# A change to a kernel

A Trainium2 kernel in Tile for eight cores. Each change is traced through the code before it is run; then its result is given, and at the end why.

## The inputs

From the reference program:

~~~python
D_MODEL = 1024
BATCH = 1
SEQ = 256
DEPTH = 1
A_HEADS = 4
A_DK = 128
A_DV = 128
A_W = A_HEADS * A_DK
A_CONV = 4
A_CHUNK = 64
B_CH = 512
B_KERNEL = 31
C_QHEADS = 8
C_KVHEADS = 2
C_HD = 64
C_QW = C_QHEADS * C_HD
C_KW = C_KVHEADS * C_HD
C_WINDOW = 128
REL_BUCKETS = 32
REL_MAX_DIST = 128
N_BRANCH = 3
N_EXPERTS = 32
TOP_K = 4
D_EXPERT = 1024
SWIGLU_LIMIT = 7.0
SWIGLU_ALPHA = 1.702
LN_EPS = 1e-5
RMS_EPS = 1e-6
DEEPNORM_ALPHA = (2 * DEPTH) ** 0.25
DEEPNORM_BETA = (8 * DEPTH) ** -0.25
IN_SPLITS = (A_W, A_W, A_W, A_W, A_HEADS, A_HEADS, 2 * B_CH, C_QW, C_KW, C_KW, N_BRANCH * D_MODEL)
N_IN = sum(IN_SPLITS)
kernel_name = "hybrid_deltanet_conformer_swa_moe"
F32 = jnp.float32
_drawn_inputs = setup_float32
def setup_float32(seed: int = 0) -> dict:
    key = jax.random.key(0)
    ks = jax.random.split(key, 32)
    L, D, E, F = DEPTH, D_MODEL, N_EXPERTS, D_EXPERT
    nrm = lambda i, shape, scale: jax.random.normal(ks[i], shape, F32) * scale
    a_log = jnp.log(jax.random.uniform(ks[5], (L, A_HEADS), F32, 1.0, 16.0))
    dt = jnp.exp(jax.random.uniform(ks[6], (L, A_HEADS), F32, math.log(1e-3), math.log(1e-1)))
    a_dt_bias = dt + jnp.log(-jnp.expm1(-dt))
    return {
        "x": nrm(0, (BATCH, SEQ, D), 1.0),
        "ln_in_g": 1.0 + nrm(1, (D,), 0.02),
        "ln_in_b": nrm(2, (D,), 0.02),
        "rel_bias": nrm(3, (REL_BUCKETS, C_QHEADS), 0.5),
        "w_in": nrm(4, (L, D, N_IN), D ** -0.5),
        "a_conv_w": nrm(7, (L, A_CONV, 3 * A_W), A_CONV ** -0.5),
        "a_log": a_log,
        "a_dt_bias": a_dt_bias,
        "a_norm_g": 1.0 + nrm(8, (L, A_DV), 0.02),
        "w_a_out": nrm(9, (L, A_W, D), A_W ** -0.5 * DEEPNORM_BETA),
        "b_dw_w": nrm(10, (L, B_KERNEL, B_CH), B_KERNEL ** -0.5),
        "b_dw_b": nrm(11, (L, B_CH), 0.02),
        "b_ln_g": 1.0 + nrm(12, (L, B_CH), 0.02),
        "b_ln_b": nrm(13, (L, B_CH), 0.02),
        "w_b_out": nrm(14, (L, B_CH, D), B_CH ** -0.5 * DEEPNORM_BETA),
        "c_sinks": nrm(15, (L, C_QHEADS), 1.0),
        "w_c_out": nrm(16, (L, C_QW, D), C_QW ** -0.5 * DEEPNORM_BETA),
        "w_out": nrm(17, (L, D, D), D ** -0.5 * DEEPNORM_BETA),
        "ln1_g": 1.0 + nrm(18, (L, D), 0.02),
        "ln1_b": nrm(19, (L, D), 0.02),
        "w_router": nrm(20, (L, D, E), D ** -0.5),
        "b_router": nrm(21, (L, E), 0.01),
        "w1": nrm(22, (L, E, D, 2 * F), D ** -0.5),
        "b1": nrm(23, (L, E, 2 * F), 0.02),
        "w2": nrm(24, (L, E, F, D), F ** -0.5 * DEEPNORM_BETA),
        "b2": nrm(25, (L, E, D), 0.02),
        "ln2_g": 1.0 + nrm(26, (L, D), 0.02),
        "ln2_b": nrm(27, (L, D), 0.02),
    }
def setup_float32(seed=0):
    import zlib
    import numpy as np
    out = dict(_drawn_inputs(seed))
    spreads = {}
    factors = {'rel_bias': 2.75,
     'a_log': 5.309,
     'a_norm_g': 21.361,
     'b_dw_b': 3.35,
     'b_ln_g': 18.666,
     'b_ln_b': 20.588,
     'c_sinks': 8.0,
     'b_router': 6.251,
     'b1': 8.0,
     'b2': 6.452,
     'ln2_g': 7.861,
     'ln2_b': 8.728}
    for name, (base, spread) in spreads.items():
        noise = np.random.default_rng([zlib.crc32(name.encode()), seed]).standard_normal(out[name].shape)
        drawn = base * np.exp(spread * noise) if base else spread * noise
        out[name] = __import__('jax').numpy.asarray(drawn.astype(out[name].dtype))
    for name, factor in factors.items():
        out[name] = (out[name] * factor).astype(out[name].dtype)
    return out
def setup_inputs():
    return {k: jnp.asarray(v).astype(jnp.bfloat16) for k, v in setup_float32(0).items()}
~~~

## The kernel

This version passes the check below. Parts that the changes do not touch are left out, as marked.

~~~python
import math
from contextlib import ExitStack
import numpy as np
import concourse.bass as bass
import concourse.tile as tile
from concourse import mybir
BF = mybir.dt.bfloat16
F32 = mybir.dt.float32
AF = mybir.ActivationFunctionType
ALU = mybir.AluOpType
AX = mybir.AxisListType
E8 = ("core_a", "core_b", "hbm")
GROUPS = [list(range(8))]
ALPHA = 2.0 ** 0.25
NEG = -1.0e30
BIG = 1.0e4
def input_shard_spec():
    return {
        "rel_bias": (None, E8),
        "a_log": (None, ("core_a", "core_b")),
        "a_dt_bias": (None, ("core_a", "core_b")),
        "a_norm_g": (None, "hbm"),
# ... lines 23 to 35 left out
def _constants():
# ... lines 37 to 42 left out
    mT = np.where((i[:, None] <= i[None, :]) & same, 0.0, -BIG)
    bq = (i[:, None] % 32 == i[None, :] % 32) / 1024.0
    cmbm = np.zeros((128, 4))
    cmbm[np.arange(32), np.arange(32) % 4] = 1.0 / 512
    early = np.concatenate([lcum, btot, mN, mT], 1).astype(np.float32)
    late = np.concatenate([bq, cmbm, np.tile(np.arange(128)[None, :], (128, 1)), (i[:, None] < i[None, :]) * 1.0], 1).astype(np.float32)
# ... lines 49 to 62 left out
def kernel(tc, ins, outs):
    nc = tc.nc
    V, S, G, T, Y = nc.vector, nc.scalar, nc.gpsimd, nc.tensor, nc.sync
# ... lines 66 to 72 left out
    scr = nc.dram_tensor("bias_scratch", [128 * 384], F32)
# ... lines 74 to 77 left out
    with es:
        wp = es.enter_context(tc.sbuf_pool(name="wp", bufs=1))
        pp = es.enter_context(tc.sbuf_pool(name="pp", bufs=1))
        NCH = 7
        w1, w2 = ins["w1"], ins["w2"]
        pieces = []
        def after(inst, name):
            tc.add_manual_dep(inst.ins, name, mybir.DependencyInfo(
                mybir.DependencyClass.Sync, mybir.DependencyReason.DATA), reason="kernel order")
        def wdma(dst, src):
            inst = Y.dma_start(out=dst, in_=src)
            depth = 4 if len(pieces) < 28 or len(pieces) > 52 else 3
            if len(pieces) >= depth:
                after(inst, pieces[-depth].ins.name)
            pieces.append(inst)
            return inst
# ... lines 94 to 110 left out
            return wt
        ident = pp.tile([128, 128], F32, name="ident")
        rankb = pp.tile([128, 128], BF, name="rankb")
        identb = pp.tile([128, 128], BF, name="identb")
        onesb = pp.tile([128, 128], BF, name="onesb")
        late = pp.tile([128, 388], F32, name="late")
        bq, cmbm, iota = late[:, 0:128], late[:, 128:132], late[:, 132:260]
        cc1 = pp.tile([128, 4], F32, name="cc1")
        mhalf = cc1[:, 0:2]
        one1 = cc1[:, 2:3]
        h1o = pp.tile([128, 256], F32, name="h1o")
        g2b = pp.tile([128, 256], BF, name="g2b")
        b2b = pp.tile([128, 256], BF, name="b2b")
        b1T = pp.tile([128, 64], F32, name="b1T")
        b2r = pp.tile([4, 1024], BF, name="b2r")
        hc = pp.tile([128, 8, 256], BF, name="hc")
        cmall = pp.tile([128, 2, 4], BF, name="cmall")
        mp = es.enter_context(ExitStack())
        ps = mp.enter_context(tc.psum_pool(name="ps", bufs=1))
        def psum(shape, dt=F32, tag="pj", bufs=None, name="pst"):
            bufs = bufs or {"pj": 2, "a": 3, "q": 1, "b": 1, "c": 1}[tag]
            return ps.tile(shape, dt, tag=tag, bufs=bufs, name=name)
        ml = mp.enter_context(tc.sbuf_pool(name="ml", bufs=1))
        m1 = mp.enter_context(ExitStack())
        m = m1.enter_context(tc.sbuf_pool(name="mix", bufs=1))
        m0 = ExitStack()
        st1 = m0.enter_context(tc.sbuf_pool(name="st1", bufs=1))
        wrm = pp.tile([128, 512], BF, name="wrm")
        onesf = ml.tile([128, 128], F32, name="onesf")
        G.memset(onesf[:], 1.0 / 1024)
        wcen = ml.tile([128, 8, 33], F32, name="wcen")
        G.memset(wcen[:, :, 32:33], 1.0 / 1024)
        V.memset(onesb[:], 1.0)
        V.memset(wrm[:], 0.0)
        V.memset(cc1[:, 0:2], -0.5)
        V.memset(cc1[:, 2:3], 1.0)
        V.memset(cc1[:, 3:4], 1e-5)
        xt = st1.tile([128, 2, 1024], BF, name="xt")
        xsrc = ins["x"][0].rearrange("(j p) d -> p j d", p=128)
        Y.dma_start(out=xt[:, 0], in_=xsrc[:, 0])
        S.dma_start(out=ident[:], in_=idtab[:, :])
        Y.dma_start(out=xt[:, 1], in_=xsrc[:, 1])
        lrow = m.tile([16, 128], BF, name="lrow")
        S.dma_start(out=lrow[0:8, :], in_=ins["ln_in_g"].rearrange("(k p) -> k p", p=128))
        S.dma_start(out=lrow[8:16, :], in_=ins["ln_in_b"].rearrange("(k p) -> k p", p=128))
        w_in = ins["w_in"][0]
        def wload(eng, t, off, width):
            eng.dma_start(out=t, in_=w_in[:, bass.ds(off, width)].rearrange("(k p) c -> p k c", p=128))
        wab = m.tile([128, 8, 2], BF, name="wab")
        wk = m.tile([128, 8, 128], BF, name="wk")
        wq = m.tile([128, 8, 128], BF, name="wq")
        wv = m.tile([128, 8, 128], BF, name="wv")
        wz = m.tile([128, 8, 64], BF, name="wz")
        wglu = m.tile([128, 8, 128], BF, name="wglu")
        wc = m.tile([128, 8, 192], BF, name="wc")
        wg = m.tile([128, 3, 8, 128], BF, name="wg")
        ear = m.tile([128, 512], F32, name="ear")
        lcum, btot, mN, mT = ear[:, 0:128], ear[:, 128:256], ear[:, 256:384], ear[:, 384:512]
        crow = m.tile([43, 128], BF, name="crow")
        sc2 = m.tile([128, 3], BF, name="sc2")
        rb = m.tile([33, 1], BF, name="rb")
        G.memset(rb[:], 1.0)
        oht = m.tile([33, 384], F32, name="oht")
        cw = ins["a_conv_w"][0]
        G.dma_start(out=crow[0:8, :], in_=cw.rearrange("t (g c) -> g t c", c=512)[0:2, :, bass.ds(hd * 128, 128)])
        G.dma_start(out=crow[8:12, 0:64], in_=cw[:, bass.ds(pid * 64 + 1024, 64)])
        G.dma_start(out=crow[8:12, 64:128], in_=cw[:, bass.ds(oth * 64 + 1024, 64)])
        G.dma_start(out=crow[12:43, 0:64], in_=ins["b_dw_w"][0])
        G.dma_start(out=crow[12:43, 64:128], in_=ins["b_dw_w"][0])
        G.dma_start(out=sc2[:, 0:1], in_=ins["a_log"][:, :].to_broadcast([128, 1]))
        G.dma_start(out=sc2[:, 1:2], in_=ins["a_dt_bias"][:, :].to_broadcast([128, 1]))
        for r in range(2):
            wload(Y, wab[:, :, r:r + 1], hd + 2048 + 4 * r, 1)
        G.dma_start(out=rb[0:32, :], in_=ins["rel_bias"][:, :])
        G.dma_start(out=oht[:], in_=ohtab[:, :])
        brow = m.tile([128, 4, 64], BF, name="brow")
# ... lines 187 to 204 left out
        wo3 = m.tile([128, 3, 8, 128], BF, name="wo3")
        for b, nm in ((1, "w_b_out"), (2, "w_c_out"), (0, "w_a_out")):
            Y.dma_start(out=wo3[0:64, b], in_=ins[nm][0].rearrange("(r p) c -> p r c", p=64))
        land1 = ml.tile([128, 8, 64], BF, name="land1")
        wout = ml.tile([128, 8, 1024], BF, name="wout")
        def quarter_row(eng, dst, src):
            eng.dma_start(
                out=dst,
                in_=bass.AP(tensor=src[0:1024].tensor, offset=src[0:1024].offset, ap=[[256, 4], [0, 32], [1, 256]]))
        wrb = ml.tile([128, 8, 32], BF, name="wrb")
        Y.dma_start(out=wrb[:], in_=ins["w_router"][0].rearrange("(k p) e -> p k e", p=128))
        brb = ml.tile([32, 32], BF, name="brb")
        Y.dma_start(out=brb[:], in_=ins["b_router"][:, :].to_broadcast([32, 32]))
        rows2 = ml.tile([80, 128], BF, name="rows2")
# ... lines 219 to 222 left out
        gb1 = ml.tile([128, 2, 256], BF, name="gb1")
        quarter_row(Y, gb1[:, 0], ins["ln1_g"][0])
        quarter_row(Y, gb1[:, 1], ins["ln1_b"][0])
        ring = {}
        for i in range(NCH):
            slots.append(wp.tile([128, 4096], BF, name="wt%d" % i))
# ... lines 229 to 234 left out
        def warm(n, ptile, behind=None):
            for _ in range(n):
                w = T.matmul(ptile, lhsT=onesb[:], rhs=wrm[:], start=True, stop=True)
                if behind is not None:
                    after(w, behind)
        def powm(dst, src):
            G.tensor_tensor(dst, src, mhalf[:, 0:src.shape[-1]], ALU.pow)
        pwm = psum([128, 512], tag="q")
# ... lines 243 to 245 left out
        lcol = m.tile([128, 16], F32, name="lcol")
        V.tensor_copy(lcol[:], pt[:])
        gin, bin_ = lcol[:, 0:8], lcol[:, 8:16]
        st = st1.tile([128, 2, 2, 6], F32, name="st")
        mv = st1.tile([128, 2, 4], F32, name="mv")
        xh = st1.tile([128, 2, 1024], F32, name="xh")
        for j in range(2):
# ... lines 253 to 260 left out
            else:
                for h in range(2):
                    hs = slice(h * 512, (h + 1) * 512)
                    if h == 0:
                        V.tensor_scalar(xh[:, j, hs], xt[:, j, hs], mv[:, j, 0:1], mv[:, j, 3:4], ALU.subtract, ALU.mult)
                    else:
                        xh_last = S.activation(xh[:, j, hs], xt[:, j, hs], AF.Identity, bias=mv[:, j, 2:3],
                                               scale=mv[:, j, 3:4]).ins.name
        hhi = m.tile([128, 8, 256], BF, name="hhi")
        hlo = m.tile([128, 8, 256], BF, name="hlo")
        tags = ("a", "b", "a", "c", "a", "b", "a", "c")
        pjk = psum([128, 256])
        for k in range(8):
# ... lines 274 to 277 left out
            hf = m.tile([128, 256], F32, tag="hf", bufs=3, name="hf")
# ... lines 279 to 282 left out
            sub_eng = V if k in (4, 7) else G
            sub = sub_eng.tensor_tensor(hlo[:, k], hf[:], hhi[:, k], ALU.subtract)
            if sub_eng is G:
                hl_last, hl_inst = sub.ins.name, sub.ins
            T.matmul(pjk[:], lhsT=wk[:, k], rhs=hhi[:, k], start=(k == 0), stop=False)
            if k > 0:
                T.matmul(pjk[:], lhsT=wk[:, k - 1], rhs=hlo[:, k - 1], start=False, stop=False)
        T.matmul(pjk[:], lhsT=wk[:, 7], rhs=hlo[:, 7], start=False, stop=True)
        m0.close()
        mb = m1.enter_context(tc.sbuf_pool(name="mb", bufs=1, reuse_waits="tile"))
        pt = psum([128, 43], BF)
        T.transpose(pt[:], crow[:], identb[0:43, 0:43])
        colv = m.tile([128, 43], F32, name="colv")
        after(V.tensor_copy(colv[:, 0:12], pt[:, 0:12]), xh_last)
        after(V.tensor_scalar(colv[:, 12:43], pt[:, 12:43], 0.5, None, ALU.mult), xh_last)
        dgs = {}
        for i in (1, 0, 2):
            dg = m.tile([128, 4, 128], BF, name="dg%d" % i)
# ... lines 301 to 303 left out
            if i != 1:
                after(bld, hl_last)
        idd = m.tile([128, 64], F32, name="idd")
        V.tensor_add(idd[:], ident[:, 0:64], ident[:, 64:128])
        dwd = m.tile([128, 31, 64], BF, name="dwd")
        bld = G.tensor_tensor(dwd[:], idd[:, None, :].to_broadcast([128, 31, 64]),
                        colv[:, 12:43].unsqueeze(2).to_broadcast([128, 31, 64]), ALU.mult)
        after(bld, hl_last)
        def proj(dst, w, lo=True, behind=None):
            n = 2 if lo else 1
            for i in range(n):
                for k in range(8):
                    mi = T.matmul(dst, lhsT=w[:, k], rhs=(hhi, hlo)[i][:, k],
                                  start=(i == 0 and k == 0), stop=(i == n - 1 and k == 7))
                    if behind is not None and k == 0:
                        after(mi, behind)
        bsa = m.tile([32, 128], F32, name="bsa")
        allA = mb.tile([128, 8, 256], BF, name="allA")
        allB = mb.tile([128, 8, 256], BF, name="allB")
        allC = mb.tile([64, 8, 256], BF, name="allC")
# ... lines 324 to 328 left out
        def xsend(dst, src, pattern="R p f -> S p R f", **kw):
            sm = sems.pop()
            inc = cc.remote_dma_broadcast_einops(dst, src, remote_sem=sm, repeat=pattern, **kw)
            cc.wait_inc(sm, inc, acquire=[dst])
        scf = m.tile([128, 4], F32, name="scf")
        after(V.tensor_copy(scf[:, 0:2], sc2[:, 0:2]), hl_last)
        dtb, sink, ealog = scf[:, 1:2], scf[:, 2:3], scf[:, 3:4]
        S.activation(ealog, scf[:, 0:1], AF.Exp)
# ... lines 337 to 342 left out
        tiny = lambda nm: m.tile([128, 2], F32, name=nm)[:]
# ... lines 344 to 349 left out
        def tanh(dst, src, scale):
            after(S.activation(dst, src, AF.Tanh, scale=scale), lnin)
        V.scalar_tensor_tensor(t0, t0, 0.0, t1, ALU.max, ALU.add)
        V.tensor_scalar(gg, t0, ealog, -1.0, ALU.mult, ALU.mult)
# ... lines 354 to 363 left out
        S.activation(eg, gcum, AF.Exp)
        V.tensor_tensor(t1, pg[:, 1], gcum, ALU.subtract)
        S.activation(ekd, t1, AF.Exp)
        gbc = m.tile([128, 2, 128], F32, name="gbc")
# ... lines 368 to 371 left out
        egf = m.tile([128, 256], F32, name="egf")
        S.activation(egf[:], pgf[:].rearrange("p b c -> p (b c)"), AF.Exp)
        dec = m.tile([128, 2, 128], F32, name="dec")
        decT = m.tile([128, 2, 128], F32, name="decT")
        for j in range(2):
            V.scalar_tensor_tensor(dec[:, j], pgf[:, j], gcum[:, j:j + 1], mN, ALU.subtract, ALU.max)
            V.scalar_tensor_tensor(decT[:, j], pgf[:, j], gcum[:, j:j + 1], mT, ALU.subtract, ALU.min)
        S.activation(dec[:], dec[:], AF.Exp, scale=-1.0)
        S.activation(decT[:], decT[:], AF.Exp)
        def split_pad(name, src):
            t = m.tile([128, 2, 264], BF, name=name)
            G.memset(t[:, :, 0:4], 0.0)
            S.activation(t[:, 0, 4:260], src, AF.Identity)
            V.tensor_tensor(t[:, 1, 4:260], src, t[:, 0, 4:260], ALU.subtract)
            return t
        def qk_head(w, dg, name, tag, pj=None):
# ... lines 388 to 396 left out
            th = m.tile([128, 256], F32, tag="th", bufs=2, name="th")
            tanh(th[:], pc[:], 0.5)
            kh = m.tile([128, 256], BF, name=name)
            V.scalar_tensor_tensor(kh[:], th[:], 1.0, pc[:], ALU.add, ALU.mult)
            sq = m.tile([128, 256], BF, tag="sq", bufs=2, name="sq")
# ... lines 402 to 408 left out
        V.reciprocal(r2k, ske)
        powm(rk_, ske)
        V.scalar_tensor_tensor(c1, beta, -1.0, r2k, ALU.mult, ALU.mult)
        V.tensor_mul(c2, c1, eg)
# ... lines 413 to 416 left out
        Pm = m.tile([128, 2, 128], BF, tag="Pm", bufs=2, name="Pm")
        for j in range(2):
            V.scalar_tensor_tensor(Pm[:, j], pk[:, j], c1[:, j:j + 1], dec[:, j], ALU.mult, ALU.mult)
        with tc.high_priority():
# ... lines 421 to 423 left out
            Pt = m.tile([128, 2, 128], BF, tag="Pt", bufs=2, name="Pt")
            S.activation(Pt[:], ptp[:], AF.Identity)
            Qb = m.tile([128, 2, 128], BF, tag="Qb", bufs=2, name="Qb")
# ... lines 427 to 441 left out
        thv = m.tile([128, 2, 128], F32, name="thv")
        tanh(thv[:], pcv_[:], 0.5)
        v2 = m.tile([128, 2, 128], F32, name="v2")
        V.scalar_tensor_tensor(v2[:], thv[:], 1.0, pcv_[:], ALU.add, ALU.mult)
        with tc.high_priority():
            for it in range(5):
# ... lines 448 to 453 left out
                Pm = m.tile([128, 2, 128], BF, tag="Pm", bufs=2, name="Pm")
                S.activation(Pm[:], pp2[:, 0], AF.Identity)
                if it < 4:
                    Pt = m.tile([128, 2, 128], BF, tag="Pt", bufs=2, name="Pt")
# ... lines 458 to 461 left out
                Qn = m.tile([128, 2, 128], BF, tag="Qb", bufs=2, name="Qb")
# ... lines 463 to 466 left out
        gs = m.tile([64, 256], F32, name="gs")
        hb2 = m.tile([64, 256], F32, name="hb2")
        tanh(gs[:], pgl[64:128, :], 0.5)
        V.scalar_tensor_tensor(hb2[:], gs[:], 1.0, pgl[0:64, :], ALU.add, ALU.mult)
        hbp = m.tile([128, 288], BF, name="hbp")
        G.memset(hbp[:, 0:30], 0.0)
        S.activation(hbp[0:64, 30:286], hb2[:], AF.Identity)
        V.tensor_tensor(hbp[64:128, 30:286], hb2[:], hbp[0:64, 30:286], ALU.subtract)
        pcb = psum([128, 2, 64], tag="b")
        for j in range(2):
            for i in range(31):
                mi = T.matmul(pcb[:, j], lhsT=hbp[:, i + j * 128:i + j * 128 + 128], rhs=dwd[:, i], start=(i == 0), stop=False)
                if i == 0:
                    after(mi, pk_last)
            T.matmul(pcb[:, j], lhsT=onesb[0:1, :], rhs=brow[0:1, 3], start=False, stop=True)
        cbs = m.tile([128, 4, 64], F32, name="cbs")
        S.activation(cbs[:, 0:2], pcb[:], AF.Identity)
        S.activation(cbs[:, 2:4], pcb[:], AF.Square)
        bst = m.tile([128, 4], F32, name="bst")
# ... lines 486 to 488 left out
        bss = m.tile([4, 128], F32, name="bss")
        V.tensor_copy(bss[:], pbt[:])
        xsend(bsa[:], bss[:], "R p f -> S (R p) f")
        rbb = m.tile([33, 128], F32, name="rbb")
        bld = V.tensor_copy(rbb[:], rb[:, 0:1].to_broadcast([33, 128]))
        after(bld, hl_last)
        pb = psum([128, 384], tag="pj")
        after(T.matmul(pb[:], lhsT=rbb[:], rhs=oht[:], start=True, stop=True), pk_last)
        ext = m.tile([128, 384], F32, name="ext")
        S.activation(ext[:], pb[:], AF.Identity)
        G.dma_start(out=scr[:].rearrange("(p c) -> p c", c=384), in_=ext[:])
        biast = m.tile([128, 256], F32, name="biast")
# ... lines 501 to 506 left out
        qkT = m.tile([128, 2, 128], BF, name="qkT")
        V.tensor_mul(qkT[:], pqk[:], decT[:])
        qdT = m.tile([128, 256], BF, name="qdT")
# ... lines 510 to 513 left out
        kdt = m.tile([128, 2, 128], BF, name="kdt")
        kbt = m.tile([128, 2, 128], BF, name="kbt")
# ... lines 516 to 519 left out
        vhl = m.tile([128, 2, 2, 128], BF, name="vhl")
        for j in range(2):
            S.activation(vhl[:, 0, j], v2[:, j], AF.Identity, scale=c3[:, j:j + 1])
            V.scalar_tensor_tensor(vhl[:, 1, j], v2[:, j], c3[:, j:j + 1], vhl[:, 0, j], ALU.mult, ALU.subtract)
        pw = psum([128, 2, 128], tag="a")
        for j in range(2):
            T.matmul(pw[:, j], lhsT=kbt[:, j], rhs=Qb[:, j], start=True, stop=True)
        wT = m.tile([128, 256], BF, name="wT")
        S.activation(wT[:], pw[:].rearrange("p a b -> p (a b)"), AF.Identity)
        after(V.tensor_copy(scf[:, 2:3], sc2[:, 2:3]), hl_last)
        pcq = psum([128, 256])
        proj(pcq[:], wc[:, :, 0:128], lo=False)
        cqk = m.tile([64, 2, 256], BF, name="cqk")
        S.activation(cqk[:, 0], pcq[0:64], AF.Identity, scale=0.125)
# ... lines 534 to 539 left out
        cv = m.tile([128, 2, 64], BF, name="cv")
# ... lines 541 to 544 left out
        sc = m.tile([128, 384], F32, name="sc")
        V.tensor_tensor(sc[:, 0:128], psc[:, 0:128], biast[:, 128:256], ALU.add)
        V.tensor_tensor(sc[:, 128:384], psc[:, 128:384], biast[:], ALU.add)
        cs = m.tile([128, 10], F32, name="cs")
# ... lines 549 to 551 left out
        prb = m.tile([128, 384], BF, name="prb")
# ... lines 553 to 560 left out
        prT = m.tile([128, 384], BF, name="prT")
        S.activation(prT[:], ppt[:], AF.Identity)
        poc = psum([128, 2, 64], tag="c")
        T.matmul(poc[:, 0], lhsT=prT[:, 0:128], rhs=cv[:, 0], start=True, stop=True)
        T.matmul(poc[:, 1], lhsT=prT[:, 128:256], rhs=cv[:, 0], start=True, stop=False)
        T.matmul(poc[:, 1], lhsT=prT[:, 256:384], rhs=cv[:, 1], start=False, stop=True)
        ocb = m.tile([128, 2, 64], BF, name="ocb")
        for j in range(2):
# ... lines 569 to 572 left out
        payC = m.tile([64, 256], BF, name="payC")
# ... lines 574 to 580 left out
        zt = m.tile([128, 2, 64], F32, name="zt")
        zg = m.tile([128, 2, 64], F32, name="zg")
        ngh = m.tile([128, 64], F32, name="ngh")
        after(V.tensor_scalar(ngh[:], brow[:, 2], 0.5, None, ALU.mult), hl_last)
        tanh(zt[:], pz[:], 0.5)
        V.scalar_tensor_tensor(zg[:], zt[:], 1.0, pz[:], ALU.add, ALU.mult)
        G.tensor_mul(zg[:], zg[:], ngh[:, None, :].to_broadcast([128, 2, 64]))
        Sf = m.tile([128, 128], F32, name="Sf")
        Sb = None
        vn = m.tile([128, 2, 2, 128], BF, name="vn")
        payss = [m.tile([128, 128], BF, name="pays%d" % i) for i in range(2)]
        payA = m.tile([128, 256], BF, name="payA")
        pos = []
        with tc.high_priority():
            for n in range(4):
# ... lines 596 to 598 left out
                pvn = psum([128, 128], tag="a")
                T.matmul(pvn[rs, :], lhsT=Qb[rs, j, rs], rhs=vhl[rs, 0, j], start=True, stop=False)
                T.matmul(pvn[rs, :], lhsT=Qb[rs, j, rs], rhs=vhl[rs, 1, j], start=False, stop=(n == 0))
                if n > 0:
                    T.matmul(pvn[rs, :], lhsT=wT[:, ts_], rhs=Sb[:], start=False, stop=True)
                S.activation(vn[rs, 0, j], pvn[rs, :], AF.Identity)
                V.tensor_tensor(vn[rs, 1, j], pvn[rs, :], vn[rs, 0, j], ALU.subtract)
                Sp = Sb
                if n < 3:
                    pS = psum([128, 128], tag="a")
                    T.matmul(pS[:], lhsT=kdt[rs, j], rhs=vn[rs, 0, j], start=True, stop=True)
                    Sb = m.tile([128, 128], BF, tag="Sbr", bufs=2, name="Sbr")
# ... lines 611 to 618 left out
                if b == 0:
                    po = psum([128, 128], tag=("q", "pj")[j])
                    pos.append(po)
                T.matmul(po[rs, :], lhsT=qkT[rs, j, rs], rhs=vn[rs, 0, j], start=True, stop=False)
                T.matmul(po[rs, :], lhsT=qkT[rs, j, rs], rhs=vn[rs, 1, j], start=False, stop=(n == 0))
                if n > 0:
                    scan_last = T.matmul(po[rs, :], lhsT=qdT[:, ts_], rhs=Sp[:], start=False, stop=True).ins.name
        with tc.high_priority():
            for j in range(2):
                osq = m.tile([128, 128], F32, tag="osq", bufs=2, name="osq")
                ssq, osc = ssqs[j], oscs[j]
                S.activation(osq[:], pos[j][:], AF.Square, accum_out=ssq[:, 0:1])
                V.scalar_tensor_tensor(ssq[:, 1:2], ssq[:, 0:1], 1.0 / 128, qe[:, j:j + 1], ALU.mult, ALU.add)
                powm(osc[:, 0:1], ssq[:, 1:2])
                on = m.tile([128, 64], F32, tag="on", bufs=2, name="on")
                V.scalar_tensor_tensor(on[:], pos[j][:, 0:64], osc[:, 0:1], zg[:, j], ALU.mult, ALU.mult)
                pays = payss[j]
                S.activation(pays[:, 0:64], on[:], AF.Identity)
                V.tensor_tensor(pays[:, 64:128], on[:], pays[:, 0:64], ALU.subtract)
                ppa = psum([128, 128], BF, tag="a")
                pay_last = T.transpose(ppa[:], pays[:], identb[:]).ins.name
# ... lines 640 to 644 left out
        bm = m.tile([128, 12], F32, name="bm")
        V.tensor_copy(bm[:, 0:4], pbs[:])
        V.tensor_mul(bm[:, 4:6], bm[:, 0:2], bm[:, 0:2])
        V.tensor_tensor(bm[:, 4:6], bm[:, 2:4], bm[:, 4:6], ALU.subtract)
        V.tensor_scalar(bm[:, 4:6], bm[:, 4:6], 0.0, 1e-5, ALU.max, ALU.add)
        powm(bm[:, 6:8], bm[:, 4:6])
        bn = m.tile([128, 2, 64], F32, name="bn")
        for j in range(2):
            V.tensor_scalar(bn[:, j], cbs[:, j], bm[:, j:j + 1], bm[:, 6 + j:7 + j], ALU.subtract, ALU.mult)
        G.tensor_mul(bn[:], bn[:], brow[:, 0][:, None, :].to_broadcast([128, 2, 64]))
        G.tensor_add(bn[:], bn[:], brow[:, 1][:, None, :].to_broadcast([128, 2, 64]))
        bt_ = m.tile([128, 2, 64], F32, name="bt_")
        S.activation(bt_[:], bn[:], AF.Tanh, scale=0.5)
        V.scalar_tensor_tensor(bn[:], bt_[:], 1.0, bn[:], ALU.add, ALU.mult)
        payb = m.tile([128, 2, 128], BF, name="payb")
        S.activation(payb[:, :, 0:64], bn[:], AF.Identity, scale=0.5)
        V.scalar_tensor_tensor(payb[:, :, 64:128], bn[:], 0.5, payb[:, :, 0:64], ALU.mult, ALU.subtract)
        ppb = psum([128, 256], BF, tag="b")
        for j in range(2):
            T.transpose(ppb[:, j * 128:(j + 1) * 128], payb[:, j], identb[:])
        payB = m.tile([128, 256], BF, name="payB")
# ... lines 666 to 670 left out
        gat = m.tile([128, 3, 256], F32, name="gat")
        pgt = psum([128, 2, 256])
        proj(pgt[:, 0], wg[:, 0], lo=False, behind=scan_last)
        proj(pgt[:, 1], wg[:, 2], lo=False, behind=scan_last)
        tanh(gat[:, 0:3:2], pgt[:], 0.5)
        V.tensor_scalar(gat[:, 0:3:2], gat[:, 0:3:2], 1.0, 0.5, ALU.add, ALU.mult)
        pgt = psum([128, 256])
        proj(pgt[:], wg[:, 1], lo=False, behind=pay_last)
        tanh(gat[:, 1], pgt[:], 0.5)
        V.tensor_scalar(gat[:, 1], gat[:, 1], 1.0, 0.5, ALU.add, ALU.mult)
        quarter_row(Y, g2b[:], ins["ln2_g"][0])
        quarter_row(Y, b2b[:], ins["ln2_b"][0])
        mine = bass.ds(V.partition_id() * 32, 32)
        h0s = ml.tile([128, 8, 32], F32, name="h0s")
# ... lines 685 to 693 left out
        lc1 = ml.tile([128, 2, 8], F32, name="lc1")
# ... lines 695 to 697 left out
        wsh = ml.tile([128, 8, 32], F32, name="wsh")
        V.tensor_tensor(wsh[:], wrb[:], wide(lc1[:, 1]), ALU.mult)
        wsum = ml.tile([128, 2, 32], F32, name="wsum")
        cb = ml.tile([32, 32], F32, name="cb")
        mxa = m.tile([128, 3, 256], F32, name="mxa")
# ... lines 703 to 709 left out
        py = psum([128, 256], tag="b")
# ... lines 711 to 715 left out
        mxf = m.tile([128, 8, 32], F32, name="mxf")
        mm = ml.tile([128, 8, 2, 32], BF, name="mm")
# ... lines 718 to 723 left out
        for h in range(2):
            ss = slice(4 * h, 4 * h + 4)
            mm_last = V.tensor_tensor(mm[:, ss, 1], mxf[:, ss], mm[:, ss, 0], ALU.subtract).ins.name
        m1.close()
        st2 = mp.enter_context(tc.sbuf_pool(name="st2", bufs=1, reuse_waits="tile"))
# ... lines 729 to 739 left out
        V.tensor_reduce(wsum[:, 1], over_e(wsh[:]), AX.X, ALU.add)
        after(T.matmul(pu[:], lhsT=onesf[:], rhs=wsum[:], start=True, stop=True), ya_last)
        after(V.tensor_tensor(wcen[:, :, 0:32], wcen[:, :, 0:32], pu[:, 0][:, None, :].to_broadcast([128, 8, 32]),
                              ALU.subtract), mm_last)
        V.scalar_tensor_tensor(cb[:], pu[0:32, 1], 1024.0, brb[:], ALU.mult, ALU.add)
        pwm = psum([128, 512], tag="c")
        warm(6, pwm[:], ya_last)
        r1 = st2.tile([128, 8, 32], F32, name="r1")
        r1a = st2.tile([128, 8, 32], F32, name="r1a")
        sq1 = st2.tile([128, 8, 32], F32, name="sq1")
        pr = psum([128, 33], tag="b")
        pq = psum([128, 1], tag="q")
        ph = psum([128, 256], tag="c")
        for h in range(2):
            hs = slice(4 * h, 4 * h + 4)
            pz = psum([128, 4, 64], tag="a")
            for k in range(4):
                for r in range(8):
                    pz_last = T.matmul(pz[:, k], lhsT=wout[:, r, (4 * h + k) * 128:(4 * h + k + 1) * 128],
                                       rhs=land1[:, r], start=(r == 0), stop=(r == 7)).ins.name
            V.tensor_tensor(r1a[:, hs], pz[:, :, 0:32], h0s[:, hs], ALU.add)
            V.tensor_tensor(r1[:, hs], pz[:, :, 32:64], r1a[:, hs], ALU.add)
            S.activation(sq1[:, hs], r1[:, hs], AF.Square)
        for h in range(2):
            ks = range(4 * h, 4 * h + 4)
            for q in range(4):
                qs = slice(q * 32, (q + 1) * 32)
                lo = 32 if q else 0
                for k in ks:
                    mi = T.matmul(pr[qs, lo:33], lhsT=r1[:, k], rhs=wcen[:, k, lo:33], start=(k == 0), stop=(k == 7))
                    if h == 0:
                        after(mi, pz_last)
            for q in range(4):
                for k in ks:
                    pq_last = T.matmul(pq[q * 32:(q + 1) * 32], lhsT=sq1[:, k], rhs=onesf[:, 0:1], start=(k == 0),
                                       stop=(k == 7)).ins.name
        for k in range(8):
            q, hh = divmod(k, 2)
            tr = T.transpose(ph[q * 32:(q + 1) * 32, hh * 128:(hh + 1) * 128], r1[:, k], ident[:])
            after(tr, pq_last)
            ph_last = tr.ins.name
        cst = st2.tile([128, 4], F32, name="cst")
        mu, rstd = cst[:, 2:3], cst[:, 3:4]
        V.tensor_copy(mu, pr[:, 32:33])
        V.tensor_mul(cst[:, 0:1], mu, mu)
        V.scalar_tensor_tensor(cst[:, 1:2], pq[:], 1e-5, cst[:, 0:1], ALU.add, ALU.subtract)
        powm(rstd, cst[:, 1:2])
        hg = st2.tile([128, 256], F32, name="hg")
        V.scalar_tensor_tensor(hg[:], ph[:], mu, gb1[:, 0], ALU.subtract, ALU.mult)
        lg = st2.tile([32, 32], F32, name="lg")
        V.scalar_tensor_tensor(lg[:], pr[0:32, 0:32], rstd[0:32], cb[:], ALU.mult, ALU.add)
        t8 = st2.tile([32, 12], F32, name="t8")
        V.max(t8[:, 0:8], lg[:])
        neg = V.tensor_scalar(t8[:, 8:9], t8[:, 0:1], -1.0, None, ALU.mult).ins.name
        ex = st2.tile([32, 32], F32, name="ex")
        S.activation(ex[:], lg[:], AF.Exp, bias=t8[:, 8:9])
        pay = st2.tile([128, 256], BF, name="pay")
        after(V.scalar_tensor_tensor(pay[:], hg[:], rstd, gb1[:, 1], ALU.mult, ALU.add), neg)
        V.scalar_tensor_tensor(ex[:], lg[:], t8[:, 3:4], ex[:], ALU.is_ge, ALU.mult, accum_out=t8[:, 9:10])
        cmo = st2.tile([32, 32], BF, name="cmo")
        V.reciprocal(t8[:, 10:11], t8[:, 9:10])
        cmo_ins = V.tensor_scalar(cmo[:], ex[:], t8[:, 10:11], None, ALU.mult).ins.name
        sm = sems.pop()
        inc = cc.remote_dma_broadcast_einops(cmall[:], cmo[:], remote_sem=sm,
                                             rearrange="R (j a) (S e) -> S (R a) j e", sizes={"a": 16})
        cc.wait_inc(sm, inc, acquire=[cmall[:]])
        xsend(hc[:], pay[:], "R (i a) d -> S (R a) i d", sizes={"a": 16})
        after(V.scalar_tensor_tensor(h1o[:], hg[:], rstd, gb1[:, 1], ALU.mult, ALU.add), cmo_ins)
        x2.close()
        mp.close()
        ep = es.enter_context(tc.sbuf_pool(name="exp", bufs=1, reuse_waits="tile"))
        ps2 = es.enter_context(tc.psum_pool(name="ps2", bufs=1))
        def psum2(shape, dt=F32, tag="ps", bufs=4, name="pst"):
            return ps2.tile(shape, dt, tag=tag, bufs=bufs, name=name)
        wp2 = es.enter_context(tc.sbuf_pool(name="wp2", bufs=1, reuse_waits="tile"))
        def refill(lo, hi):
            for i in order[lo:hi]:
                ring[i] = load_chunk(i)
        slots += [wp2.tile([128, 4096], BF, name="wt%d" % i) for i in range(NCH, 2 * NCH)]
        refill(NCH, 2 * NCH)
        land2 = ep.tile([128, 8, 256], BF, name="land2")
        fa = ep.tile([128, 8, 256], BF, name="fa")
        x3 = ExitStack()
        cc = x3.enter_context(tc.collective(
            replica_groups=GROUPS, shared_outs=[land2[:], fa[:]], sems=2))
        sems = list(cc.sems)
        acts = [ep.tile([128, 8, 128], BF, name="act%d" % e) for e in range(4)]
        for e in range(4):
            G.memset(acts[e][:], 0.0)
        acc = [psum2([128, 2, 256], tag="acc%d" % i, bufs=1, name="acc") for i in range(4)]
        warm(6, acc[0][:], ph_last)
        mk = ep.tile([128, 2, 4], BF, name="mk")
        V.tensor_scalar(mk[:], cmall[:], 0.0, None, ALU.is_gt)
        mkf = ep.tile([128, 2, 4], F32, name="mkf")
        V.tensor_scalar(mkf[:], cmall[:], 0.0, None, ALU.is_gt)
        cm = ep.tile([128, 2, 4], F32, name="cm")
        V.tensor_scalar(cm[:], cmall[:], 0.5, None, ALU.mult)
        cmh = ep.tile([128, 2, 4], BF, name="cmh")
        G.tensor_scalar(cmh[:], cmall[:], 0.5, None, ALU.mult)
        prk = psum2([128, 3, 4])
        T.matmul(prk[:, 0], lhsT=rankb[:], rhs=mk[:, 0], start=True, stop=True)
        T.matmul(prk[:, 1], lhsT=rankb[:], rhs=mk[:, 1], start=True, stop=False)
        T.matmul(prk[:, 1], lhsT=onesb[:], rhs=mk[:, 0], start=False, stop=True)
        T.matmul(prk[:, 2], lhsT=onesb[:], rhs=mk[:, 0], start=True, stop=False)
        prk_last = T.matmul(prk[:, 2], lhsT=onesb[:], rhs=mk[:, 1], start=False, stop=True).ins.name
        for i in range(4):
            after(T.matmul(acc[i][:], lhsT=wrm[:, 0:128], rhs=wrm[:], start=True, stop=False), prk_last)
        rk = ep.tile([128, 3, 4], F32, name="rk")
        V.tensor_copy(rk[:], prk[:])
        cnti = ep.tile([1, 5], mybir.dt.int32, name="cnti")
        cntf = ep.tile([1, 1], F32, name="cntf")
        ENG = [mybir.EngineType.PE, mybir.EngineType.Activation, mybir.EngineType.DVE, mybir.EngineType.Pool,
               mybir.EngineType.SP]
        why = "it counts tokens, of which there are 256"
        sels = [ep.tile([128, 2, 128], BF, name="sel%d" % e) for e in range(4)]
        def select(dst, e, ranks, behind=None):
            for j in range(2):
                mi = V.tensor_scalar(dst[:, j], iota, ranks[:, j, e:e + 1], mkf[:, j, e:e + 1], ALU.is_equal, ALU.mult)
                if behind is not None:
                    after(mi, behind)
            return mi.ins.name
        with tc.high_priority():
# ... lines 862 to 864 left out
            most = nc.values_load(cnti[:, 4:5], engines=ENG, min_val=0, max_val=256,
                                  skip_runtime_bounds_check_because=why)
        after(V.tensor_copy(cnti[:, 0:4], rk[0:1, 2]), sel_first)
        b2x = ep.tile([4, 1024], BF, name="b2x")
        after(V.tensor_scalar(b2x[:], b2r[:], 2.0, None, ALU.mult), sel_first)
        ffn = ep.tile([128, 4, 2, 256], BF, name="ffn")
        copied = []
        def gather_tokens(sel, cap, tag="xg", bufs=2):
            xg = ep.tile([128, 8, 128], BF, tag=tag, bufs=bufs, name="xg")
            for half in range(2):
                px = psum2([128, 4, 128])
                for kk in range(4):
                    k = half * 4 + kk
# ... lines 878 to 890 left out
        def scaled(e, sel, tag):
            sw = ep.tile([128, 2, 128], BF, name="sw%s" % tag)
            for j in range(2):
                G.tensor_scalar(sw[:, j], sel[:, j], cm[:, j, e:e + 1], None, ALU.mult)
            return sw
        def turned(sws_, tag):
            pst2 = psum2([128, len(sws_), 2, 128], BF)
            for i, sw in enumerate(sws_):
                for j in range(2):
                    T.transpose(pst2[:, i, j], sw[:, j], identb[:])
            swT = ep.tile([128, len(sws_), 2, 128], BF, name="swT%s" % tag)
            S.activation(swT[:], pst2[:], AF.Identity)
            return swT
        def up(e, xg, act, cap, middle=None):
            ch = [ring[i] for i in range(e * 6, e * 6 + 4)]
            w1k = [ch[k // 2][:, (k % 2) * 2048:(k % 2 + 1) * 2048] for k in range(8)]
            for q in range(2):
                gt = ep.tile([128, 4, 128], F32, tag="gt", bufs=2, name="gt")
                ln = ep.tile([128, 4, 128], F32, tag="ln", bufs=2, name="ln")
                for half, dst in ((0, gt), (1, ln)):
                    ph_ = psum2([128, 4, 128])
                    for f in range(4):
                        fb = half * 8 + q * 4 + f
# ... lines 914 to 920 left out
                sg_ = ep.tile([128, 4, 128], F32, tag="sg_", bufs=2, name="sg_")
# ... lines 922 to 927 left out
        def down(e, act, swT, last):
            ch = [ring[e * 6 + 4], ring[e * 6 + 5]]
            w2k = [ch[k // 4][:, (k % 4) * 1024:(k % 4 + 1) * 1024] for k in range(8)]
            yb = ep.tile([128, 4, 256], BF, tag="yb", bufs=2, name="yb")
            for h in range(2):
                hs = slice(h * 512, (h + 1) * 512)
                py = psum2([128, 2, 256])
                for f in range(8):
                    T.matmul(py[:], lhsT=act[:, f], rhs=w2k[f][:, hs], start=(f == 0), stop=(f == 7))
                S.activation(yb[:, 2 * h:2 * h + 2], py[:], AF.Identity)
            for h in range(2):
                for j in range(2):
                    T.matmul(acc[2 * j + h][:], lhsT=swT[:, j], rhs=yb[:, 2 * h:2 * h + 2],
                             start=False, stop=last)
        first = gather_tokens(sels[0], 128, "xg0", 1)
        for e in range(1, 4):
            select(sels[e], e, rk, copied[1])
        sws = [scaled(e, sels[e], e) for e in range(4)]
        def experts(cap, last):
            xgs, swTs = [first], []
            for e in range(4):
                def middle():
                    if e < 3:
                        xgs.append(gather_tokens(sels[e + 1], cap))
                    if e == 1:
                        swTs.append(turned(sws, "a"))
                        pct = psum2([4, 2, 128], BF)
                        for j in range(2):
                            T.transpose(pct[:, j], cmh[:, j], identb[:])
                        cmT = ep.tile([4, 2, 128], BF, name="cmT")
                        S.activation(cmT[:], pct[:], AF.Identity)
                        for h in range(2):
                            for j in range(2):
                                T.matmul(acc[2 * j + h][:], lhsT=cmT[:, j], rhs=b2x[:, h * 512:(h + 1) * 512],
                                         start=False, stop=False)
                up(e, xgs[e], acts[e], cap, middle)
                if e < 2:
                    refill(14 + 4 * e, 18 + 4 * e)
                if e > 0:
                    down(e - 1, acts[e - 1], swTs[0][:, e - 1], False)
                if e == 1:
                    refill(22, 24)
            down(3, acts[3], swTs[0][:, 3], last)
        def finish():
            for j in range(2):
                V.tensor_copy(ffn[:, 0:2, j], acc[2 * j][:])
                S.activation(ffn[:, 2:4, j], acc[2 * j + 1][:], AF.Identity)
# ... lines 975 to 978 left out
        with few.Else():
            pieces[:] = sent
            experts(128, False)
            with tc.If(most > 128):
                rk2 = ep.tile([128, 2, 4], F32, name="rk2")
                V.tensor_scalar(rk2[:], rk[:, 0:2], -128.0, None, ALU.add)
                for e in range(4):
                    cnt = nc.values_load(cnti[:, e:e + 1], engines=ENG, min_val=0, max_val=256,
                                         skip_runtime_bounds_check_because=why)
                    with tc.If(cnt > 128):
                        selx = ep.tile([128, 2, 128], BF, tag="selx", name="selx")
                        select(selx, e, rk2)
                        xgx = gather_tokens(selx, 128)
                        swx = turned([scaled(e, selx, "x")], "x")[:, 0]
                        actx = ep.tile([128, 8, 128], BF, tag="actx", name="actx")
                        pieces.clear()
                        for i in range(e * 6, e * 6 + 6):
                            ring[i] = load_chunk(i)
                        up(e, xgx, actx, 128)
                        down(e, actx, swx, False)
            for i in range(4):
                T.matmul(acc[i][:], lhsT=wrm[:, 0:128], rhs=wrm[:], start=False, stop=True)
            finish()
        rs2 = ep.tile([128, 256], F32, name="rs2")
        ffv = ffn[:].rearrange("p q j d -> p (q j) d")
        sm = sems.pop()
        inc = cc.remote_dma_broadcast_einops(land2[:], ffv, remote_sem=sm, rearrange="R (S a) i d -> S (i a) R d")
        cc.wait_inc(sm, inc, acquire=[land2[:]])
        prs2 = psum2([128, 256])
        for r in range(8):
            T.matmul(prs2[:], lhsT=identb[:], rhs=land2[:, r], start=(r == 0), stop=(r == 7))
        sm2 = ep.tile([128, 1], F32, name="sm2")
        V.scalar_tensor_tensor(rs2[:], h1o[:], ALPHA, prs2[:], ALU.mult, ALU.add, accum_out=sm2[:])
        fin = ep.tile([128, 256], F32, name="fin")
        a = ep.tile([128, 8], F32, name="lna2")
        sqt = ep.tile([128, 256], F32, name="lnsq2")
        S.activation(sqt[:], rs2[:], AF.Square, accum_out=a[:, 1:2])
        V.tensor_copy(a[:, 0:1], sm2[:])
        pst = psum2([128, 2])
        T.matmul(pst[:], lhsT=bq, rhs=a[:, 0:2], start=True, stop=True)
        V.tensor_copy(a[:, 2:4], pst[:])
        V.tensor_mul(a[:, 4:5], a[:, 2:3], a[:, 2:3])
        V.scalar_tensor_tensor(a[:, 5:6], a[:, 3:4], 1e-5, a[:, 4:5], ALU.add, ALU.subtract)
        powm(a[:, 6:7], a[:, 5:6])
        V.scalar_tensor_tensor(fin[:], rs2[:], a[:, 2:3], g2b[:], ALU.subtract, ALU.mult)
        fb_ = ep.tile([128, 256], BF, name="fb_")
        V.scalar_tensor_tensor(fb_[:], fin[:], a[:, 6:7], b2b[:], ALU.mult, ALU.add)
        xsend(fa[:], fb_[:])
        x3.close()
        for q in range(4):
            eng = (Y, S, Y, S)[q]
            eng.dma_start(out=out[0][:, q * 256:(q + 1) * 256].rearrange("(r p) d -> p r d", p=32),
                          in_=fa[q * 32:(q + 1) * 32])
~~~

## The check

Each version is built for the chip and then run in the instruction-level simulator with its race detector on. The run must end, and the outputs must be finite and agree with the reference within bounds. A version can fail by a data race, a semaphore race, a deadlock, NaN or inf, wrong values, a read of memory that it has not written, or a refusal by the build. The simulator fills memory that was never written with NaN and refuses most reads of bytes that still belong to an earlier tile. Tile gives a tile its slot at its first write; tiles of one tag take their slots in the order in which the code first writes them, while other ready work may be reordered; a deadlock over slots is found when the kernel is built.

## Change 1, to the kernel above

~~~diff
--- before.py
+++ after.py
@@ -145,6 +145,9 @@
         V.memset(cc1[:, 0:2], -0.5)
         V.memset(cc1[:, 2:3], 1.0)
         V.memset(cc1[:, 3:4], 1e-5)
+        epsc = pp.tile([128, 3], F32, name="epsc")
+        V.memset(epsc[:], 0.0)
+        V.memset(epsc[:, 1:2], 256e-5)
         xt = st1.tile([128, 2, 1024], BF, name="xt")
         xsrc = ins["x"][0].rearrange("(j p) d -> p j d", p=128)
         Y.dma_start(out=xt[:, 0], in_=xsrc[:, 0])
@@ -785,7 +788,6 @@
         V.scalar_tensor_tensor(cst[:, 1:2], pq[:], 1e-5, cst[:, 0:1], ALU.add, ALU.subtract)
         powm(rstd, cst[:, 1:2])
         hg = st2.tile([128, 256], F32, name="hg")
-        V.scalar_tensor_tensor(hg[:], ph[:], mu, gb1[:, 0], ALU.subtract, ALU.mult)
         lg = st2.tile([32, 32], F32, name="lg")
         V.scalar_tensor_tensor(lg[:], pr[0:32, 0:32], rstd[0:32], cb[:], ALU.mult, ALU.add)
         t8 = st2.tile([32, 12], F32, name="t8")
@@ -794,7 +796,7 @@
         ex = st2.tile([32, 32], F32, name="ex")
         S.activation(ex[:], lg[:], AF.Exp, bias=t8[:, 8:9])
         pay = st2.tile([128, 256], BF, name="pay")
-        after(V.scalar_tensor_tensor(pay[:], hg[:], rstd, gb1[:, 1], ALU.mult, ALU.add), neg)
+        after(V.scalar_tensor_tensor(hg[:], ph[:], mu, gb1[:, 0], ALU.subtract, ALU.mult), neg)
         V.scalar_tensor_tensor(ex[:], lg[:], t8[:, 3:4], ex[:], ALU.is_ge, ALU.mult, accum_out=t8[:, 9:10])
         cmo = st2.tile([32, 32], BF, name="cmo")
         V.reciprocal(t8[:, 10:11], t8[:, 9:10])
@@ -803,8 +805,11 @@
         inc = cc.remote_dma_broadcast_einops(cmall[:], cmo[:], remote_sem=sm,
                                              rearrange="R (j a) (S e) -> S (R a) j e", sizes={"a": 16})
         cc.wait_inc(sm, inc, acquire=[cmall[:]])
+        paid = V.scalar_tensor_tensor(pay[:], hg[:], rstd, gb1[:, 1], ALU.mult, ALU.add)
+        after(paid, cmo_ins)
+        pay_ins = paid.ins.name
         xsend(hc[:], pay[:], "R (i a) d -> S (R a) i d", sizes={"a": 16})
-        after(V.scalar_tensor_tensor(h1o[:], hg[:], rstd, gb1[:, 1], ALU.mult, ALU.add), cmo_ins)
+        after(V.scalar_tensor_tensor(h1o[:], hg[:], rstd, gb1[:, 1], ALU.mult, ALU.add), pay_ins)
         x2.close()
         mp.close()
         ep = es.enter_context(tc.sbuf_pool(name="exp", bufs=1, reuse_waits="tile"))
@@ -1014,13 +1019,14 @@
         sqt = ep.tile([128, 256], F32, name="lnsq2")
         S.activation(sqt[:], rs2[:], AF.Square, accum_out=a[:, 1:2])
         V.tensor_copy(a[:, 0:1], sm2[:])
-        pst = psum2([128, 2])
-        T.matmul(pst[:], lhsT=bq, rhs=a[:, 0:2], start=True, stop=True)
-        V.tensor_copy(a[:, 2:4], pst[:])
-        V.tensor_mul(a[:, 4:5], a[:, 2:3], a[:, 2:3])
-        V.scalar_tensor_tensor(a[:, 5:6], a[:, 3:4], 1e-5, a[:, 4:5], ALU.add, ALU.subtract)
+        V.tensor_scalar(a[:, 2:3], sm2[:], -1.0, None, ALU.mult)
+        pst = psum2([128, 3])
+        T.matmul(pst[:], lhsT=bq, rhs=epsc[:], start=True, stop=False)
+        T.matmul(pst[:], lhsT=bq, rhs=a[:, 0:3], start=False, stop=True)
+        V.tensor_copy(a[:, 3:4], pst[:, 0:1])
+        va = V.scalar_tensor_tensor(a[:, 5:6], pst[:, 2:3], a[:, 3:4], pst[:, 1:2], ALU.mult, ALU.add)
         powm(a[:, 6:7], a[:, 5:6])
-        V.scalar_tensor_tensor(fin[:], rs2[:], a[:, 2:3], g2b[:], ALU.subtract, ALU.mult)
+        after(V.scalar_tensor_tensor(fin[:], rs2[:], a[:, 3:4], g2b[:], ALU.subtract, ALU.mult), va.ins.name)
         fb_ = ep.tile([128, 256], BF, name="fb_")
         V.scalar_tensor_tensor(fb_[:], fin[:], a[:, 6:7], b2b[:], ALU.mult, ALU.add)
         xsend(fa[:], fb_[:])
~~~

### Trace

1. The diff, hunk by hunk.
 - Setup hunk: new `epsc` in pool `pp`, [128, 3] F32 in SBUF, memset to 0.0, then column 1 to 256e-5, both on `V`.
 - Router hunk, first part: the `hg` computation leaves its place before `lg`. It reads PSUM `ph`, `mu` and `gb1`.
 - Router hunk, second part: `hg` is issued where `pay` was, with `after(..., neg)`.
 - Router hunk, third part: `pay` moves behind the `cmall` send and its `wait_inc`, with `after(paid, cmo_ins)`. `h1o` now follows `pay_ins`.
 - Last-norm hunk: `a[:, 2:3]` becomes the negated `sm2`. `pst` grows to [128, 3] and is filled by a two-matmul group, `epsc` then `a[:, 0:3]`. Column 0 is copied to `a[:, 3:4]`. `a[:, 5:6]` is built directly from `pst` columns 2 and 1. `fin` subtracts `a[:, 3:4]` and is placed after `va`.

2. Setup: who writes `epsc` before it is read? `V.memset(epsc[:], 0.0)` covers all 128 x 3 elements, and the second memset overwrites column 1. Both run on `V` on overlapping bytes of one tile, so the write-after-write is tracked. The only reader is `T.matmul(pst[:], lhsT=bq, rhs=epsc[:], ...)`, ordered behind both. The growth is 12 bytes a partition before padding. It needs no total.

3. Router: does `hg` still precede its readers? `neg` comes from `t8[:, 8:9]`, which comes from `V.max(t8[:, 0:8], lg[:])`. `lg` needs `pr`, `rstd` and `cb`, none of which depends on `hg`. The new edge therefore runs lg, max, neg, hg with no way back. `hg` reads `ph`, complete after the eight transposes, and `mu` in `cst[:, 2:3]`. It is written in full before `pay` and `h1o` read it.

4. Can the moved `pay` make a cycle with the collective? `cmo` is computed from `ex` and `t8[:, 10:11]` alone. The first send moves `cmo` to `cmall` and needs no `pay`.
 - `paid` waits for `cmo_ins`, an instruction on the same engine that does not wait on `cmall`. No printed line makes any `V` instruction that feeds `cmo` wait on `paid`.
 - `sm = sems.pop()` for `cmall` still precedes the pop inside `xsend(hc[:], pay[:], ...)`. Semaphore assignment and send order are the same on all eight cores.
 - Even if the `cmall` wait held `V`, each core's `cmo` is sent before that wait, so the wait can be met on every core. `paid` only runs later.

5. `h1o` after `pay_ins`: both read `hg`, `rstd` and `gb1[:, 1]` and write different tiles. `after(..., pay_ins)` runs forward in `V` program order. `mp.close()` follows in the code, and the new pools are declared with `reuse_waits="tile"`. The moved readers are recorded accesses before that close.

6. Last norm, values. `bq` is 1/1024 where the row and column agree modulo 32, so each output sums four partitions.
 - `epsc` gives column 1 the value 4 x 256e-5 / 1024 = 1e-5 and columns 0 and 2 zero.
 - With `a[:, 0:3]` = (sum, sum of squares, negated sum), `pst` holds mean, mean square + 1e-5, and -mean.
 - `a[:, 5:6]` is intended as (-mean) x mean + (mean square + 1e-5), the same variance plus epsilon as before.
 - `fin` subtracts `a[:, 3:4]`, the mean.
 The algebra is right.

7. Are all matmul inputs written? Column 0 comes from `V.tensor_copy(a[:, 0:1], sm2[:])`. Column 1 is the `accum_out` of the Square on `S`. Column 2 is the new `tensor_scalar`. The old `a[:, 4:5]` is no longer written, and no later printed line reads it.

8. The accumulation group: the first matmul has `start=True, stop=False` and the second `start=False, stop=True`, over the same three columns, in program order on `T`. The Trainium skill's PSUM page says matmuls complete in program order, so the second adds to what the first wrote. `pst` uses tag "ps" with four buffers, behind `prs2` in the order of first writes, and only `prs2` needs to be alive beside it. The four `acc` banks are separate. The early-ready `epsc` matmul can claim its slot before `a` is ready without blocking `prs2`, whose first write comes earlier. Slots and banks hold.

9. Operands of the new vector instructions. `V.tensor_copy(a[:, 3:4], pst[:, 0:1])` has one PSUM input and an SBUF output. `V.tensor_scalar(a[:, 2:3], sm2[:], ...)` is all SBUF.
 The next is `V.scalar_tensor_tensor(a[:, 5:6], pst[:, 2:3], a[:, 3:4], pst[:, 1:2], ALU.mult, ALU.add)`. Its first tensor input is `pst[:, 2:3]`, its pointer scalar is `a[:, 3:4]` in SBUF, and its second tensor input is `pst[:, 1:2]`. Both tensor inputs lie in PSUM.
 Does a rule bear on this? The Trainium skill's PSUM page says a VectorE instruction may take at most one tensor input from PSUM. Given two, trn2 reads the second as zeros and reports no error. Pointer scalars do not count, but here neither PSUM operand is in the scalar position.

10. Does being one column wide exempt the operand? In `scalar_tensor_tensor` the fourth argument is the second tensor stream, as in `V.scalar_tensor_tensor(cst[:, 1:2], pq[:], 1e-5, cst[:, 0:1], ...)`, where the second tensor is SBUF. The lines before it take `mu` through `V.tensor_copy(mu, pr[:, 32:33])` and square the SBUF copy. The removed code did the same: `V.tensor_copy(a[:, 2:4], pst[:])` brought both statistics into SBUF before the multiply and the subtraction. The exemption does not apply, so the instruction breaks the operand rule.

11. What would follow if it were executed as the chip does? The second input would be zero, so `a[:, 5:6]` = -mean squared, at most 0. `powm(a[:, 6:7], a[:, 5:6])` raises that to -0.5: NaN for any nonzero mean, which would reach `fb_` and the output. That comes only after a build that lets the operand through. An illegal operand pair is static and known at build time, so a checking build stops first.

12. The remaining `after(V.scalar_tensor_tensor(fin[:], ...), va.ins.name)` orders two instructions of `V` forward. `fin` has SBUF tensor inputs `rs2` and `g2b` and the scalar `a[:, 3:4]`. No further fault there.

13. Weighing. The router reordering, the semaphore use, the slots, the initialisation and the algebra all close. The one fault is the two-PSUM-input `scalar_tensor_tensor` of step 9, present on every schedule. The likeliest first failure is refusal of the instruction by the build. If it were let through, NaN at `powm` would be next, and a build and simulator without the rule would give right values.

Verdict before the run: the build refuses it (chance of passing: 17 in 100).

### Result

The version was refused by the build.

~~~text
ValueError: I-4257: both tensor inputs of this Vector instruction are in PSUM, and the engine takes the second as zeros. Copy one of them to SBUF first
I-4257 was traced at kernel.py:1123
~~~

## Trying a fix

Step 9 found it: I-4257 names the `va` instruction, whose tensor inputs `pst[:, 2:3]` and `pst[:, 1:2]` both lie in PSUM. The repair here brings one into SBUF; widening the copy already there needs no further instruction. No other printed Vector line has this slip.

~~~diff
--- before.py
+++ after.py
@@ -1024,6 +1024,6 @@
         T.matmul(pst[:], lhsT=bq, rhs=epsc[:], start=True, stop=False)
         T.matmul(pst[:], lhsT=bq, rhs=a[:, 0:3], start=False, stop=True)
-        V.tensor_copy(a[:, 3:4], pst[:, 0:1])
-        va = V.scalar_tensor_tensor(a[:, 5:6], pst[:, 2:3], a[:, 3:4], pst[:, 1:2], ALU.mult, ALU.add)
+        V.tensor_copy(a[:, 3:5], pst[:, 0:2])
+        va = V.scalar_tensor_tensor(a[:, 5:6], pst[:, 2:3], a[:, 3:4], a[:, 4:5], ALU.mult, ALU.add)
         powm(a[:, 6:7], a[:, 5:6])
         after(V.scalar_tensor_tensor(fin[:], rs2[:], a[:, 3:4], g2b[:], ALU.subtract, ALU.mult), va.ins.name)
~~~

The copy puts the mean in `a[:, 3:4]` and mean square plus 1e-5 in `a[:, 4:5]`, a column free since the change. The instruction then has one PSUM tensor input, and its result is the old variance plus epsilon. No tile grows. The remaining risk is a fault hidden behind the refusal, in the space for `epsc`, the early matmul on `pst` or the moved router lines; the trace found none there, so a pass is likely. Chance of passing: 89 in 100.

The patched version was refused by the build.

~~~text
(Matmult: I-1309)Source Kernel "test_kernel:timed_kernel"File "kernel.py",line 781 [INTERNAL_ERROR] [NCC_IBIR151] PSUM partition on transpose matrix multiplication outputs must be 0, got partition 32 instead! - Please open a support ticket at https:/issues/new. You may also be able to obtain more information using the 'XLA_IR_DEBUG' and 'XLA_HLO_DEBUG' environment variables.
~~~

### A second try, on top of the first

The run shows the first fault gone: I-4257 no longer appears, and another refusal shows. I-1309, at line 781, is a transpose whose PSUM output starts at partition 32 where 0 is demanded. By the diff's numbering line 781 is `tr = T.transpose(ph[q * 32:(q + 1) * 32, ...` : `k` = 2 gives `q` = 1, hence partition 32. The change only moved that line by the three `epsc` lines, and the kernel before it passes with the same line, so the message does not show what set the refusal off. The repair tried here fills the same quarters of `ph` without transpose mode. A plain matmul of `r1[:, k]` against `ident` does so, as the `pr` matmuls already write at `qs`. The other printed transposes start at partition 0.

~~~diff
--- before.py
+++ after.py
@@ -779,5 +779,5 @@
         for k in range(8):
             q, hh = divmod(k, 2)
-            tr = T.transpose(ph[q * 32:(q + 1) * 32, hh * 128:(hh + 1) * 128], r1[:, k], ident[:])
+            tr = T.matmul(ph[q * 32:(q + 1) * 32, hh * 128:(hh + 1) * 128], lhsT=r1[:, k], rhs=ident[:], start=True, stop=True)
             after(tr, pq_last)
             ph_last = tr.ins.name
~~~

Each matmul gives `r1[:, k]` transposed, 32 by 128, in its old place in `ph`. It is a closed group, so a later `start=True` in the same quadrant clears bits and keeps the data. Both operands are F32, as in the `pr` matmuls, so rounding should stay negligible. Edges through `tr` and `ph_last` remain. The risk is a transpose in a left-out line with the same output start, or that the refusal has a cause the printed lines do not show. Chance of passing: 80 in 100.

The patched version passed the check.

The build now accepts the version, and the check's values hold with the two printed edits together. The patch cures both refusals for the check; no run tested the matmul hunk without the copy hunk, and none was made on a chip. It gives up transpose mode for the eight writes of `ph`. Why the kernel before the change passed with those transposes stays unexplained. By the diff's numbering `va` stands at line 1027, not at the 1123 of the first message; what ties I-4257 to it is the operand pair that the message describes, and that the message is gone once the copy is widened.

## Why change 1 failed

Two rules bear on the case; the first decides the refusal of change 1. The first is in the message and on the Trainium skill's PSUM page: a VectorE instruction may take at most one tensor input from PSUM, and a pointer scalar does not count. Before the change, `V.tensor_copy(a[:, 2:4], pst[:])` protected these lines, since the multiply and the subtraction read SBUF copies. The change copied only column 0 and read the other two in place.

The second rule comes from the build's second message alone: as the message puts it for I-1309, an F32 transpose into `ph` in this version, the PSUM output has to start at partition 0. A plain matmul against `ident` is not in transpose mode and gives the same block. Nothing printed protected the transposes into `ph` before: the same line passed in the kernel before the change, so that rule by itself does not explain why the refusal came only then. The last run shows that the build accepts the version without transpose mode there; it does not show what set the refusal off.

On a chip. The build refuses this version, so no program exists and nothing reaches a chip.

The trace in hindsight. The forecast of a refusal was right. Steps 9 and 10 decided it. One clause is false: step 5 says that the new pools are declared with `reuse_waits="tile"`, which holds for `ep` and `wp2`, but `ps2` is printed as `tc.psum_pool(name="ps2", bufs=1)` without it. The verdict did not rest on that clause. Step 13's "The one fault" was not borne out as a count of what stood before a pass: once the operand pair was mended, the build refused a transpose into `ph`, on a line that the change does not edit and the trace did not question beyond counting its eight writes as complete. Step 6's arithmetic recounts: 4 x 256e-5 / 1024 = 1e-5. Step 11 describes execution past the build, which was not run; nor was step 13's split between NaN and right values. Step 13 left open whether the build enforces the operand rule; the first message settles that it does. The patched version keeps the `epsc` group, the three-column `pst` and the order of the router hunks, so its pass supports the conclusions of steps 3 to 8 for the simulator, with `ph` now filled by plain matmuls. Step 4 spoke only for printed lines.

To carry over. When a change removes a PSUM-to-SBUF copy, or narrows it to fewer columns, list the memory of both tensor inputs of each VectorE instruction that read the copy: at most one may be PSUM, and a pointer scalar does not count. A refusal by the build can hide another, on a line that the change does not edit.
